# A change to a kernel

A Trainium2 kernel in Tile. Each change is traced through the code before it is run; then its result is given, and at the end why.

## The inputs

From the reference program:

~~~python
D_MODEL = 1024
BATCH = 1
SEQ = 2048
DEPTH = 2
DEC_BATCH = 8
DEC_SEQ = 4
PAST_LEN = 16384
PAGE_SIZE = 128
N_MIXERS = 2
N_ATTN_LAYERS = (DEPTH + 1) // 2
N_LRU_LAYERS = DEPTH // 2
N_HEADS = 8
N_KV_HEADS = 2
HEAD_DIM = D_MODEL // N_HEADS
ATTN_WIDTH = N_HEADS * HEAD_DIM
KV_WIDTH = N_KV_HEADS * HEAD_DIM
N_IDX_HEADS = 16
IDX_DIM = 64
TOPK_MAX = 256
ROPE_THETA = 500000.0
ROT_FRAC = 4
Q_BLOCK = 128
ATTN_SPLITS = (ATTN_WIDTH, KV_WIDTH, KV_WIDTH, N_IDX_HEADS * IDX_DIM, IDX_DIM, N_IDX_HEADS, ATTN_WIDTH)
IN_A = sum(ATTN_SPLITS)
LRU_WIDTH = D_MODEL
N_LRU_BLOCKS = 4
LRU_BLOCK = LRU_WIDTH // N_LRU_BLOCKS
CONV_W = 4
LRU_C = 8.0
EPS = 1e-6
POOL_SLACK = 1.25
kernel_name = "hybrid_dsa_rglru_adaln_step"
F32 = jnp.float32
~~~

The reference program's inputs, by name, type and shape:

~~~text
x_prompt: float32 [1, 2048, 1024]
x_sample: float32 [8, 4, 1024]
cache_k: float32 [1, 1280, 128, 2, 128]
cache_v: float32 [1, 1280, 128, 2, 128]
cache_idx_k: float32 [1, 1280, 128, 64]
state_conv: float32 [1, 8, 3, 1024]
state_h: float32 [1, 8, 1024]
page_table: int32 [8, 128]
c_prompt: float32 [1, 1024]
c_sample: float32 [8, 1024]
norm_g: float32 [2, 1024]
ada_w: float32 [2, 1024, 3072]
ada_b: float32 [2, 3072]
attn_w_in: float32 [1, 1024, 3664]
attn_q_norm: float32 [1, 128]
attn_k_norm: float32 [1, 128]
attn_w_out: float32 [1, 1024, 1024]
lru_w_in: float32 [1, 1024, 2048]
lru_conv_w: float32 [1, 4, 1024]
lru_conv_b: float32 [1, 1024]
lru_w_a: float32 [1, 4, 256, 256]
lru_b_a: float32 [1, 1024]
lru_w_x: float32 [1, 4, 256, 256]
lru_b_x: float32 [1, 1024]
lru_lam: float32 [1, 1024]
lru_w_out: float32 [1, 1024, 1024]
~~~

## The kernel

This version passes the check below. Parts that the changes do not touch are left out, as marked.

~~~python
import math
from contextlib import ExitStack
import numpy as np
import concourse.bass as bass
import concourse.tile as tile
from concourse import mybir
from concourse._compat import with_exitstack
F32 = mybir.dt.float32
F32R = mybir.dt.float32r
BF16 = mybir.dt.bfloat16
I32 = mybir.dt.int32
U32 = mybir.dt.uint32
# ... lines 13 to 15 left out
PSUM = bass.MemoryType.PSUM
DRAM = bass.MemoryType.DRAM
P = 128
D = 1024
S = 2048
NT = S // P
KT = D // P
H = 8
HD = 128
IH = 16
ID = 64
NB = 8
TD = 4
RS = NB * TD
# ... lines 30 to 33 left out
NEG = -1.0e30
# ... lines 35 to 47 left out
def _inv_cdf(p):
    lo, hi = -12.0, 12.0
    for _ in range(200):
# ... lines 51 to 56 left out
def _constants():
    c = {}
    r = np.arange(P)
    c["ident"] = np.eye(P, dtype=np.float32)
    c["causal"] = np.where(r[None, :] <= r[:, None], 0.0, NEG).astype(np.float32)
    z = np.zeros((P, NT), np.float32)
    cf = np.zeros((P, NT), np.float32)
    for t in range(2 * P, S):
# ... lines 65 to 74 left out
    c["s_nm"] = np.where((r[:, None] < 4) & (j4[None, :] < r[:, None]), NEG, 0.0).astype(np.float32)
# ... lines 76 to 82 left out
    for row in range(RS):
# ... lines 84 to 89 left out
    for order in (
        ["ident", "causal", "tk_z", "tk_c", "tk_h", "iota9"],
        ["s_lt", "s_nm", "s_rt", "s_slot", "iota256", "sel0", "s_e9", "one9"],
    ):
        at, cols = {}, 0
# ... lines 95 to 100 left out
_ROPE_P = np.ascontiguousarray(
    _rope_table(np.arange(S)).reshape(NT, P, 64).transpose(1, 0, 2).reshape(P, NT * 64)
)
_ROPE_S = np.ascontiguousarray(np.tile(_rope_table(PAST + np.arange(TD)), (NB, 1)))
# ... lines 105 to 111 left out
def rope(k, eng, z, nh, d, tab, tmp_pool, rows=P):
# ... lines 113 to 115 left out
    t1 = tmp_pool.tile([P, nh, r], F32, tag=f"rp1_{nh * r}", name="rp1")[:rows]
    t2 = tmp_pool.tile([P, nh, r], F32, tag=f"rp2_{nh * r}", name="rp2")[:rows]
# ... lines 118 to 135 left out
def rstd(k, pool, ss, n, rows, cols, tag):
    ms = pool.tile([P, cols], F32, tag=f"ms_{tag}", name="ms")[:rows]
    rs = pool.tile([P, cols], F32, tag=f"rs_{tag}", name="rs")[:rows]
    k.nc.vector.tensor_scalar(ms, ss, 1.0 / n, EPS, ALU.mult, ALU.add)
    k.nc.gpsimd.tensor_tensor(rs, ms, k.mhalf[:rows, :cols], ALU.pow)
# ... lines 141 to 146 left out
def setup(k, ctx, tc):
# ... lines 148 to 159 left out
    nc.vector.tensor_copy(k.ident_r, k.ident)
# ... lines 161 to 169 left out
def cond_t(k, pool, pps):
# ... lines 171 to 174 left out
    nc.scalar.activation(c, c, AF.Silu, bias=0.0, scale=1.0)
    ps = pps.tile([P, 512], F32, tag="z", name="cps")
    for j in range(KT):
        nc.tensor.transpose(ps[:, j * 16 : j * 16 + 9], c[:, j * P : (j + 1) * P], k.ident[:9, :9])
# ... lines 179 to 182 left out
def ada(k, li, pool, wpool, pps):
# ... lines 184 to 186 left out
    for part, name in ((1, "s"), (0, "b"), (2, "gate")):
        for half in range(2):
# ... lines 189 to 196 left out
            rows = pool.tile([41, 512], F32, tag="mrow", name="mrow")
            nc.vector.tensor_tensor(rows, ps[:41, :], ab, ALU.add)
            if name == "s":
                g = pool.tile([41, 512], F32, tag="grow", name="grow")
                nc.scalar.dma_start(g, dram_ap(k.a["norm_g"], li * D + n0, [[0, 41], [1, 512]]))
                nc.vector.scalar_tensor_tensor(rows, rows, k.one9[:41], g, ALU.add, ALU.mult)
            sl = slice(n0, n0 + 512)
            pb = pps.tile([P, 512], F32, tag="z", name="bps")
            nc.tensor.matmul(pb[:RS], k.s_e9[:41, :], rows, start=True, stop=True)
# ... lines 206 to 209 left out
            nc.tensor.matmul(pb[:1], k.sel0[:41, 0:1], rows, start=True, stop=True)
# ... lines 211 to 213 left out
def make_h(k, x, s, b, pool, pps, tpool, eng):
# ... lines 215 to 217 left out
    nc.scalar.activation(h, x, AF.Square, bias=0.0, scale=1.0, accum_out=ss)
# ... lines 219 to 223 left out
    for c in range(2):
        ps = pps.tile([P, 4, P], F32, tag="tr", name="htr")
        for j in range(4):
            nc.tensor.transpose(ps[:, j, :], h[:, (4 * c + j) * P : (4 * c + j + 1) * P], k.ident)
        split_ps(k, hi[:, 4 * c : 4 * c + 4, :], lo[:, 4 * c : 4 * c + 4, :], ps)
    return hi, lo
def load_w(k, src, row_stride, c0, w, wpool, engs, base=0):
    nc = k.nc
    out = []
    for kk in range(0, KT, 2):
# ... lines 234 to 239 left out
        out.append((hi, lo))
# ... lines 241 to 244 left out
    mm(ps, ah, bh, start=start, stop=False)
    mm(ps, ah, bl, start=False, stop=False)
    mm(ps, al, bh, start=False, stop=stop)
def evac_in(k, gi, i, ps, pool, eng):
# ... lines 249 to 251 left out
    rows = slice(i * P, (i + 1) * P)
    if gi == 0:
# ... lines 254 to 257 left out
        nc.scalar.activation(aw, w, AF.Abs, bias=0.0, scale=1.0 / 32.0)
        sg = k.sg_all[:, i, :]
        nc.vector.tensor_scalar(sg, w, 0.0, 2.0, ALU.is_ge, ALU.mult)
        nc.vector.tensor_scalar(sg, sg, -1.0, None, ALU.add)
        rope(k, eng, z, 1, ID, tab, pool)
        nc.sync.dma_start(k.o["ik_prompt"][rows, :], z[:, 0, :])
        off, n = G0 - a, b - G0
    elif gi in (1, 2):
# ... lines 266 to 272 left out
    elif gi in (3, 4, 5):
# ... lines 274 to 276 left out
        if gi == 3:
            nc.scalar.dma_start(k.o["v_prompt"][rows, :], z[:, 2:4, :].rearrange("p h d -> p (h d)"))
        sq = pool.tile([P, nh, HD], F32, tag="sq", name="sq", bufs=1)
        nc.scalar.activation(sq, z[:, :nh, :], AF.Square, bias=0.0, scale=1.0)
# ... lines 281 to 287 left out
        if gi == 3:
            nc.sync.dma_start(k.o["k_prompt"][rows, :], z[:, :nh, :].rearrange("p h d -> p (h d)"))
# ... lines 290 to 295 left out
    nc.scalar.activation(g[:, :n], ps[:, off : off + n], AF.Silu, bias=0.0, scale=1.0)
    c0 = a + off - G0
    nc.scalar.dma_start(k.g_d[i][:, c0 : c0 + n], g[:, :n])
def sample_h(k, li, x, pool, pps, tag):
    nc = k.nc
    ss = pool.tile([P, 2], F32, tag="sh_ss", name="sh_ss")
    for half in range(2):
        junk = pool.tile([P, 512], F32, tag="u", name="junk")
        nc.scalar.activation(junk[:RS], x[half], AF.Square, bias=0.0, scale=1.0, accum_out=ss[:RS, half : half + 1])
# ... lines 305 to 314 left out
    ps = pps.tile([P, KT, RS], F32, tag="tr", name="shps")
    for j in range(KT):
        nc.tensor.transpose(ps[:, j, :], x[j // 4][:, j % 4 * P : (j % 4 + 1) * P], k.ident[:RS, :RS])
# ... lines 318 to 325 left out
    ps = pst[:RS, :]
# ... lines 327 to 331 left out
def sample_evac(k, gi, ps, pool):
# ... lines 333 to 341 left out
    elif gi in (1, 2):
# ... lines 343 to 346 left out
    elif gi in (3, 4, 5):
# ... lines 348 to 353 left out
        nc.scalar.activation(sq, z[:, :nh, :], AF.Square, bias=0.0, scale=1.0)
# ... lines 355 to 371 left out
    nc.scalar.activation(g[:, :n], ps[:, off : off + n], AF.Silu, bias=0.0, scale=1.0)
    c0 = a + off - G0
    nc.sync.dma_start(k.sg_d[:, c0 : c0 + n], g[:, :n])
def sample_scores(k, pool, pps):
    nc = k.nc
    V = nc.vector
# ... lines 378 to 381 left out
    ps = pps.tile([P, 512], F32, tag="st", name="ptps")
    nc.tensor.transpose(ps[:, 0:8], ptf, k.ident[:8, :8])
    V.tensor_copy(k.pages, ps[:, 0:8])
    idx = pool.tile([P, 8, NB], I32, tag="s_idx", name="s_idx", bufs=1)
# ... lines 386 to 391 left out
    for o in range(2):
        for m in range(8):
            c0 = (2 * m + o) * ID
            nc.tensor.transpose(qps[:, o, m, :], qf[:, c0 : c0 + 2 * ID], k.ident[:RS, :RS])
    bd = pool.tile([P, NB, 2, TD, IH], F32, tag="bd", name="bd", bufs=1)
    V.memset(bd, 0.0)
    for par in range(2):
        pr = slice(par * 64, par * 64 + 64)
# ... lines 400 to 408 left out
    V.tensor_tensor(
        wm, k.s_w.unsqueeze(1).to_broadcast([RS, RS, IH]), k.ident[:RS, :RS].unsqueeze(2).to_broadcast([RS, RS, IH]), ALU.mult
    )
    ps = pps.tile([P, 512], F32, tag="st", name="s_wps")
    nc.tensor.matmul(ps, k.ones128[:RS], wm.rearrange("p r h -> p (r h)"), start=True, stop=True)
    wb = pool.tile([P, NB, TD * IH], F32, tag="s_wb", name="s_wb", bufs=1)
    V.tensor_copy(wb.rearrange("p b c -> p (b c)"), ps)
    ps = pps.tile([P, 512], F32, tag="st", name="s_kps")
    nc.tensor.transpose(ps[:ID, 0:RS], k.s_ki[:, 0, :], k.ident[:RS, :RS])
    kn = pool.tile([ID, RS], F32, tag="s_kn", name="s_kn", bufs=1)
    V.tensor_copy(kn, ps[:ID, 0:RS])
    ps = pps.tile([P, 512], F32, tag="sd", name="s_nps")
    for b in range(NB):
# ... lines 422 to 429 left out
    V.tensor_tensor(sn3, sn3, k.s_nm[:TD].unsqueeze(1).to_broadcast([TD, NB, TD]), ALU.add)
    rows = bass.AP(tensor=k.a["cache_idx_k"].tensor, offset=0, ap=[[1024, 1280 * 8], [1, 1024]])
    for b in range(NB):
        for e in range(8):
            raw = pool.tile([P, 1024], F32, tag="s_raw", name="s_raw")
            nc.gpsimd.indirect_dma_start(
                out=raw, out_offset=None, in_=rows, in_offset=bass.IndirectOffsetOnAxis(ap=idx[:, e, b : b + 1], axis=0)
            )
            for g in range(2):
                tp = pps.tile([P, 4, P], F32, tag="st", name="s_tp")
                for j in range(4):
                    nc.tensor.transpose(tp[:, j, :], raw[:, (g * 4 + j) * P : (g * 4 + j + 1) * P], k.ident)
# ... lines 442 to 455 left out
def sample_threshold(k, pool, pps):
    nc = k.nc
    V = nc.vector
    u, cand, m, f, keep = (pool.tile([P, RS], I32, tag=f"st_{x}", name=f"st_{x}", bufs=1) for x in "ucmfk")
    cnt = pool.tile([P, RS], F32, tag="st_cnt", name="st_cnt", bufs=1)
    cn = pool.tile([TD, RS], F32, tag="st_cn", name="st_cn", bufs=1)
    junk = pool.tile([P, P], BF16, tag="st_junk", name="st_junk", bufs=1)
# ... lines 463 to 470 left out
    def total(op, ps):
        V.tensor_tensor(cn, k.SN, fT[:TD], op)
        V.tensor_tensor(cnt[:TD], cnt[:TD], cn, ALU.add)
        nc.tensor.matmul(ps[:, 0:RS], k.ones128, cnt, start=True, stop=True)
        return ps[:, 0:RS]
    def count(op, ps):
        for r in range(RS):
            V.tensor_scalar(junk, k.SC[:, r, :], fT[:, r : r + 1], None, op, ALU.add, accum_out=cnt[:, r : r + 1])
        return total(op, ps)
    def count_top(op, ps):
        V.tensor_tensor(ge, C, fT.unsqueeze(2).to_broadcast([P, RS, 16]), op)
        V.tensor_reduce(cnt, ge, AX.X, ALU.add)
        return total(op, ps)
    def bisect(counter, ps):
        V.memset(u, 0)
        for bit in range(31, -1, -1):
            V.tensor_scalar(cand, u, top if bit == 31 else 1 << bit, None, ALU.bitwise_or)
            to_float(cand)
            V.tensor_scalar(keep, counter(ALU.is_ge, ps), TOPK - 0.5, None, ALU.is_ge)
# ... lines 490 to 494 left out
    ps = pps.tile([P, 512], F32, tag="sd", name="st_ps")
# ... lines 496 to 498 left out
    for hf in range(2):
        V.tensor_tensor(full[:, hf, :], C[:, :, hf * 8 + 7], fT, ALU.is_ge)
# ... lines 501 to 511 left out
    V.tensor_scalar(k.s_need, count(ALU.is_gt, ps4), -1.0, float(TOPK), ALU.mult, ALU.add)
def sample_select(k, pool, pps):
    nc = k.nc
    V = nc.vector
    def t32(name, n=1, dt=F32):
        return pool.tile([P, RS * n], dt, tag=f"ss_{name}", name=f"ss_{name}", bufs=1)
    thr, need = k.sT, k.s_need
    mnew = pool.tile([TD, RS, TD], F32, tag="ss_mnew", name="ss_mnew", bufs=1)
    V.tensor_tensor(
        mnew, k.SN.unsqueeze(2).to_broadcast([TD, RS, TD]), k.ident[:TD, :TD].unsqueeze(1).to_broadcast([TD, RS, TD]), ALU.mult
    )
    new = t32("new", 4)
    ps = pps.tile([P, 512], F32, tag="st", name="ss_nps")
# ... lines 525 to 528 left out
    fl = pool.tile([P, NB], I32, tag="ss_fl", name="ss_fl", bufs=1)
    pc, ph = (pool.tile([P, NB], F32, tag=f"ss_p{x}", name=f"ss_p{x}", bufs=1) for x in "ch")
# ... lines 531 to 536 left out
    for j, x in ((P, ph), (P + 1, pc)):
        V.tensor_copy(R[:, :, j].rearrange("p (b t) -> p b t", t=TD), x.unsqueeze(2).to_broadcast([P, NB, TD]))
# ... lines 539 to 542 left out
    for q in range(4):
        rr = slice(q * HR, (q + 1) * HR)
# ... lines 545 to 547 left out
        V.tensor_tensor(gt, x, bc, ALU.is_gt)
# ... lines 549 to 559 left out
        V.tensor_tensor(rank, rank, need[:, rr].unsqueeze(2).to_broadcast([P, HR, P]), ALU.is_le)
# ... lines 561 to 572 left out
    V.tensor_tensor(ngt3, new3, thr.unsqueeze(2).to_broadcast([P, RS, TD]), ALU.is_gt)
    V.tensor_tensor(neq3, new3, thr.unsqueeze(2).to_broadcast([P, RS, TD]), ALU.is_equal)
    V.tensor_tensor(run, need, teq, ALU.subtract)
    ok = t32("ok")
    for j in range(TD):
        V.scalar_tensor_tensor(ok, run, 0.5, neq3[:, :, j], ALU.is_ge, ALU.mult)
# ... lines 579 to 585 left out
    V.tensor_tensor(ms[:, :RS].rearrange("p (b t) -> p b t", t=TD), npast.rearrange("p (b t) -> p b t", t=TD), rt.to_broadcast([P, NB, TD]), ALU.mult)
    V.tensor_reduce(k.s_np, ms[:, :RS].rearrange("p (b t) -> p b t", t=TD), AX.X, ALU.add)
    V.tensor_scalar(ngt, ngt, -1.0, -NEG, ALU.add, ALU.mult)
    for j in range(TD):
        m4 = ms[:, :RS].rearrange("p (b t) -> p b t", t=TD)
        V.tensor_tensor(m4, ngt3[:, :, j].rearrange("p (b t) -> p b t", t=TD), rt.to_broadcast([P, NB, TD]), ALU.mult)
# ... lines 592 to 594 left out
    for r in range(RS):
        ge = pool.tile([P, 256], F32, tag="ss_ge", name="ss_ge")
        oh = pool.tile([P, 256], BF16, tag="ss_oh", name="ss_oh")
        V.tensor_scalar(ge, k.iota256, base[:, r : r + 1], None, ALU.is_ge)
        V.scalar_tensor_tensor(oh, k.iota256, cum[:, r : r + 1], ge, ALU.is_lt, ALU.mult)
        ps = pps.tile([P, 2, 256], F32, tag="sd", name="ss_ohps")
        for hf in range(2):
            nc.tensor.matmul(ps[:, hf, 0:130], oh[:, hf * P : (hf + 1) * P], R[:, r, :], start=True, stop=True)
        junk = pool.tile([P, P], BF16, tag="ss_junk", name="ss_junk", bufs=1)
        for hf in range(2):
            V.tensor_scalar(junk, ps[:, hf, 0:P], k.s_slot[:, hf : hf + 1], None, ALU.is_le, ALU.add, accum_out=tok[:, hf, r : r + 1])
# ... lines 606 to 610 left out
def sample_attend(k, pool, pps):
    nc = k.nc
    V = nc.vector
    scale = HD ** -0.5
    tr = {}
    for name, src in (("q", k.sq_d), ("g", k.sg_d)):
        ps = pps.tile([P, H, RS], F32, tag="st", name="sa_tp")
        for half in range(2):
            row = pool.tile([P, 512], F32, tag="sa_kT", name="sa_row")[:RS]
            nc.sync.dma_start(row, src[:, half * 512 : half * 512 + 512])
            for h in range(4):
                nc.tensor.transpose(ps[:, half * 4 + h, :], row[:, h * HD : (h + 1) * HD], k.ident[:RS, :RS])
        t = pool.tile([P, H, RS], F32, tag=f"sa_{name}T", name=f"sa_{name}T", bufs=1)
# ... lines 624 to 627 left out
    ps = pps.tile([P, 2, RS], F32, tag="st", name="sa_knp")
    for kv in range(2):
        nc.tensor.transpose(ps[:, kv, :], kn[:, kv, :], k.ident[:RS, :RS])
# ... lines 631 to 636 left out
    for b in range(NB):
        vs = {}
        bt = slice(b * TD, b * TD + TD)
# ... lines 640 to 642 left out
        s_ps = [pps.tile([P, 512], F32, tag="sd", name="sa_s") for _ in range(2)]
# ... lines 644 to 646 left out
        for t in range(TD):
            r = b * TD + t
            ktp = pps.tile([P, 2, 2, P], F32, tag="st", name="sa_ktp")
            for hf in range(2):
# ... lines 651 to 656 left out
                for kv in range(2):
                    nc.tensor.transpose(ktp[:, kv, hf, :], kr[:, kv * HD : (kv + 1) * HD], k.ident)
# ... lines 659 to 665 left out
        row = pool.tile([P, 2, 260], F32, tag="sa_r", name="sa_r")
        mask = pool.tile([P, 256], F32, tag="sa_m", name="sa_m", bufs=1)
        V.tensor_scalar(mask, k.iota256, k.s_np[:, b : b + 1], NEG, ALU.is_ge, ALU.mult)
        mx = pool.tile([P, 2], F32, tag="sa_mx", name="sa_mx")
        sm = pool.tile([P, 2], F32, tag="sa_sm", name="sa_sm")
        for kv in range(2):
            V.tensor_tensor(row[:, kv, 0:256], s_ps[kv][:, 0:256], mask, ALU.add)
            V.tensor_tensor(row[:, kv, 256:260], s_ps[kv][:, 256:260], k.s_new[:, b, :], ALU.add)
        V.tensor_reduce(mx, row, AX.X, ALU.max)
        V.tensor_scalar(mx, mx, -scale, None, ALU.mult)
        for kv in range(2):
            nc.scalar.activation(row[:, kv, :], row[:, kv, :], AF.Exp, bias=mx[:, kv : kv + 1], scale=scale, accum_out=sm[:, kv : kv + 1])
# ... lines 678 to 681 left out
        for kv in range(2):
            for hf in range(2):
                nc.tensor.transpose(pp[:, kv, hf, :], row[:, kv, hf * P : (hf + 1) * P], k.ident)
            nc.tensor.transpose(pn[:TD, kv, :], row[:, kv, 256:260], k.ident)
# ... lines 686 to 704 left out
        for kv in range(2):
            nc.tensor.transpose(ot[:, kv].rearrange("p t h -> p (t h)"), o[:, kv, :], k.ident)
# ... lines 707 to 713 left out
def phase_a(k):
    nc, tc = k.nc, k.tc
    with ExitStack() as es:
        pool = es.enter_context(tc.tile_pool(name="a_w", bufs=2))
        sp = es.enter_context(tc.tile_pool(name="a_s", bufs=1, side="right"))
        k.sT = sp.tile([P, RS], F32, tag="sT", name="sT")
        k.s_need = sp.tile([P, RS], F32, tag="s_need", name="s_need")
        k.pages = sp.tile([P, NB], F32, tag="pages", name="pages")
        k.ones128 = sp.tile([P, P], F32, tag="ones128", name="ones128")
        nc.gpsimd.memset(k.ones128, 1.0)
        k.s_rows = sp.tile([P, 2, RS], I32, tag="s_rows", name="s_rows")
        k.s_np = sp.tile([P, NB], F32, tag="s_np", name="s_np")
        k.s_new = sp.tile([P, NB, TD], F32, tag="s_new", name="s_new")
        k.s_ki = sp.tile([RS, 1, ID], F32, tag="s_ki", name="s_ki")
        k.s_w = sp.tile([RS, IH], F32, tag="s_w", name="s_w")
        wpool = es.enter_context(tc.tile_pool(name="a_wt", bufs=4))
        bc = es.enter_context(tc.tile_pool(name="a_bc", bufs=1))
        pps = es.enter_context(tc.tile_pool(name="a_ps", bufs=2, space=PSUM))
# ... lines 732 to 743 left out
        with tc.tile_pool(name="a_ada", bufs=2) as ap:
# ... lines 745 to 756 left out
        with tc.tile_pool(name="a_sc", bufs=2, side="right") as scp:
# ... lines 758 to 763 left out
        with tc.tile_pool(name="a_st", bufs=2, side="right") as ssp:
            sample_threshold(k, ssp, pps)
        with tc.tile_pool(name="a_ss", bufs=1, side="right") as ssp:
# ... lines 767 to 770 left out
        for hf in range(2):
            hs = []
            if hf == 1:
                with tc.tile_pool(name="a_ada1", bufs=1, side="right") as ap:
                    ada(k, 1, ap, wpool, pps)
                    with tc.tile_pool(name="a_sa", bufs=2, side="right") as ssp:
                        sample_attend(k, ssp, pps)
            for i in range(hf * half, (hf + 1) * half):
                x = pool.tile([P, D], F32, tag="x", name="x")
                nc.sync.dma_start(x, k.a["x_prompt"][i * P : (i + 1) * P, :])
                hs.append(make_h(k, x, s_bc, b_bc, pool, pps, tpool, nc.vector if hf else nc.gpsimd))
            for gi, (a, b) in enumerate(GROUPS):
# ... lines 783 to 785 left out
                for n in range(half):
                    i = hf * half + n
                    ps = pps.tile([P, 512], F32, tag="z", name="zps")
                    for kk in range(KT):
                        hi, lo = hs[n]
# ... lines 791 to 797 left out
def widths(n):
    out = []
    at = 0
    while n - at > 512:
        w = 384 if n - at == 640 else 512
        out.append((at, w))
        at += w
    out.append((at, n - at))
    return out
def prep_keys(k, kt, pool, pd):
    nc = k.nc
    rows = slice(kt * P, (kt + 1) * P)
    kv = pool.tile([P, 2, HD], F32, tag="kload", name="kload")
    nc.sync.dma_start(kv, k.o["k_prompt"][rows, :].rearrange("p (h d) -> p h d", h=2))
    nc.scalar.dma_start(k.v_sb[kt], k.o["v_prompt"][rows, :])
    ik = pool.tile([P, 2, ID], F32, tag="ikload", name="ikload")
    for j in range(2):
        nc.sync.dma_start(ik[:, j, :], k.o["ik_prompt"][rows, :])
    ps = pd.tile([P, 4, P], F32, tag="dots", name="kps")
    for j in range(2):
        nc.tensor.transpose(ps[:, j, :], kv[:, j, :], k.ident)
    nc.tensor.transpose(ps[:, 2, :], ik.rearrange("p a d -> p (a d)"), k.ident)
    kc = slice(kt * P, (kt + 1) * P)
# ... lines 821 to 831 left out
    ps = pd.tile([P, 4, P], F32, tag="dots", name="qips")
# ... lines 833 to 836 left out
def indexer(k, tiles, scores, pool, spool, pd):
    nc = k.nc
    units = [(qt, c, w) for qt in tiles for c, w in widths((qt + 1) * P)]
    qT, sc = {}, {}
    todo = [(qt, hh) for qt in tiles for hh in range(4)]
# ... lines 842 to 845 left out
    def head(u, h):
        qt, c, w = units[u]
        if qt not in sc:
            sc[qt] = spool.tile([P, S], F32, tag="score", name="score")
            scores.append(sc[qt])
        acc = sc[qt][:, c : c + w]
        q = qT[qt, h // 4][:, h % 4, :]
        ps = pd.tile([P, 512], F32, tag="dots", name="dots")
        nc.tensor.matmul(ps[:, :w], q, k.ki_hi[:, c : c + w], start=True, stop=False)
        nc.tensor.matmul(ps[:, :w], q, k.ki_lo[:, c : c + w], start=False, stop=True)
        eng, tag, bufs = (nc.gpsimd, "relu_g", 2) if h < GP_HEADS else (nc.vector, "relu", 3)
        r = pool.tile([P, 512], F32, tag=tag, name="relu", bufs=bufs)
        nc.scalar.activation(r[:, :w], ps[:, :w], AF.Relu, bias=0.0, scale=1.0)
# ... lines 859 to 870 left out
    for u, (qt, c, w) in enumerate(units):
        for n, h in enumerate(range(GP_HEADS, IH)):
# ... lines 873 to 883 left out
def topk(k, tiles, scores, pool, mpool, spool):
    nc = k.nc
    V = nc.vector
    G = len(tiles)
# ... lines 888 to 891 left out
    for j, qt in enumerate(tiles):
        n = min(512, qt * P)
        V.bn_stats(st[:, j, :], scores[j][:, :n])
# ... lines 895 to 897 left out
    t0, t1 = tiles[0], tiles[-1] + 1
    V.tensor_tensor(sl, sd, k.tk_c[:, t0:t1], ALU.mult)
    cur = pool.tile([P, 2, G], F32, tag="tk_cur", name="tk_cur")
    T, cnt = cur[:, 0, :], cur[:, 1, :]
    V.tensor_tensor(T, sd, k.tk_z[:, t0:t1], ALU.mult)
    V.tensor_tensor(T, T, mv[:, :, 0], ALU.add)
    lo = pool.tile([P, 2, G], F32, tag="tk_lo", name="tk_lo")
    hi = pool.tile([P, 2, G], F32, tag="tk_hi", name="tk_hi")
    V.memset(lo, 0.0)
    V.memset(lo[:, 1, :], 1.0e9)
    V.memset(hi, 0.0)
    V.memset(hi[:, 1, :], -1.0e9)
# ... lines 910 to 921 stand in the diff
        V.copy_predicated(lo, up.to_broadcast([P, 2, G]), cur)
        V.copy_predicated(hi, dn.to_broadcast([P, 2, G]), cur)
        V.scalar_tensor_tensor(tn, cnt, mid, sl, ALU.subtract, ALU.mult)
        V.tensor_tensor(tn, tn, T, ALU.add)
        V.tensor_tensor(den, lo[:, 1, :], hi[:, 1, :], ALU.subtract)
        V.reciprocal(rec, den)
        V.scalar_tensor_tensor(fr, lo[:, 1, :], mid, rec, ALU.subtract, ALU.mult)
        V.tensor_tensor(dh, hi[:, 0, :], lo[:, 0, :], ALU.subtract)
        V.tensor_tensor(fr, fr, dh, ALU.mult)
        V.tensor_tensor(fr, fr, lo[:, 0, :], ALU.add)
        V.tensor_scalar(br[:, 0, :], den, 1.0e8, None, ALU.is_lt)
        V.copy_predicated(tn, br[:, 0, :], fr)
        V.tensor_scalar(e, cnt, mid, None, ALU.subtract)
        V.tensor_tensor(e, e, e, ALU.mult)
# ... lines 936 to 977 stand in the diff
    u, cand, m, f, keep = (pool.tile([P, G], I32, tag=f"tx_{x}", name=f"tx_{x}", bufs=1) for x in "ucmfk")
    cnt = pool.tile([P, G], F32, tag="tx_cnt", name="tx_cnt", bufs=1)
    V.memset(u, 0)
    top = -(1 << 31)
    def to_float(src):
        V.tensor_scalar(m, src, 31, None, ALU.arith_shift_right)
        V.tensor_scalar(m, m, -1, top, ALU.bitwise_xor, ALU.bitwise_or)
        V.tensor_tensor(f, src, m, ALU.bitwise_xor)
    for bit in range(31, -1, -1):
        V.tensor_scalar(cand, u, top if bit == 31 else 1 << bit, None, ALU.bitwise_or)
        to_float(cand)
# ... lines 989 to 1011 stand in the diff
    q = pool.tile([P, 4, HD], F32, tag="qload", name="qload")
    nc.sync.dma_start(q, k.q_d[qt][:, cols].rearrange("p (h d) -> p h d", d=HD))
    u = Ctx()
    u.qt, u.kv, u.mask, u.cols = qt, kv, mask, cols
    u.g = pool.tile([P, 512], F32, tag="gload", name="gload")
    nc.sync.dma_start(u.g, k.g_d[qt][:, cols])
    ps = pps.tile([P, 4, P], F32, tag="t", name="qps")
    for j in range(4):
        nc.tensor.transpose(ps[:, j, :], q[:, j, :], k.ident)
    u.qh = pool.tile([P, 4, P], F32R, tag="qTh", name="qTh")
    u.ql = pool.tile([P, 4, P], F32R, tag="qTl", name="qTl")
    split_ps(k, u.qh, u.ql, ps)
    u.sums = pool.tile([P, 4], F32, tag="sums", name="sums")
    return u
def attend_scores(k, u, j, pool, spool, pqk):
# ... lines 1027 to 1033 stand in the diff
        mm3(k, s[:, :w], (u.qh[:, j, :], u.ql[:, j, :]), (k.kT_hi[:, u.kv, c : c + w], k.kT_lo[:, u.kv, c : c + w]), True, True)
        nm = pool.tile([P, 1], F32, tag="mx", name="mx", bufs=4)
        nc.vector.tensor_tensor_reduce(
            sp[:, c : c + w], s[:, :w], u.mask[:, c : c + w], 1.0, -3.0e38 if mx is None else mx, ALU.add, ALU.max, nm
        )
        mx = nm
    neg = pool.tile([P, 1], F32, tag="neg", name="neg", bufs=4)
    nc.gpsimd.tensor_scalar(neg, mx, -scale, 0.0, ALU.mult, ALU.add)
    nc.scalar.activation(sp[:, :L], sp[:, :L], AF.Exp, bias=neg, scale=scale, accum_out=u.sums[:, j : j + 1])
    return sp
def attend_values(k, u, j, sp, pool, pps, po):
# ... lines 1045 to 1047 left out
    for k0 in range(0, u.qt + 1, 4):
        n = min(4, u.qt + 1 - k0)
        pt_ps = pps.tile([P, 4, P], F32, tag="t", name="pt_ps")
        for i in range(n):
            nc.tensor.transpose(pt_ps[:, i, :], sp[:, (k0 + i) * P : (k0 + i + 1) * P], k.ident)
# ... lines 1053 to 1059 left out
    if j == 3:
# ... lines 1061 to 1063 left out
        for h in range(4):
            c = slice(h * HD, (h + 1) * HD)
            nc.vector.scalar_tensor_tensor(og[:, c], u.o[:, h, :], rs[:, h : h + 1], u.g[:, c], ALU.mult, ALU.mult)
        nc.scalar.dma_start(k.o_d[u.qt][:, u.cols], og)
def phase_b(k):
    nc, tc = k.nc, k.tc
    with ExitStack() as es:
        pool = es.enter_context(tc.tile_pool(name="b_w", reuse_waits="tile", bufs=2))
        kp = es.enter_context(tc.tile_pool(name="b_k", reuse_waits="tile", bufs=1))
        spool = es.enter_context(tc.tile_pool(name="b_s", reuse_waits="tile", bufs=4))
        mpool = es.enter_context(tc.tile_pool(name="b_m", reuse_waits="tile", bufs=4))
        pd = es.enter_context(tc.tile_pool(name="b_pd", reuse_waits="tile", bufs=3, space=PSUM))
        pqk = es.enter_context(tc.tile_pool(name="b_pqk", reuse_waits="tile", bufs=2, space=PSUM))
        pps = es.enter_context(tc.tile_pool(name="b_pt", reuse_waits="tile", bufs=2, space=PSUM))
        po = es.enter_context(tc.tile_pool(name="b_po", reuse_waits="tile", bufs=1, space=PSUM))
        k.kT_hi = kp.tile([P, 2, S], F32R, tag="kT_hi", name="kT_hi")
        k.kT_lo = kp.tile([P, 2, S], F32R, tag="kT_lo", name="kT_lo")
        k.ki_hi = kp.tile([P, S], F32R, tag="ki_hi", name="ki_hi")
        k.ki_lo = kp.tile([P, S], F32R, tag="ki_lo", name="ki_lo")
        k.v_sb = [kp.tile([P, 256], F32, tag=f"v{i}", name=f"v{i}") for i in range(NT)]
        def run(tiles, masks):
            todo = [(qt, kv, mk) for qt, mk in zip(tiles, masks) for kv in range(2)]
            units = [attend_unit(k, *todo[0], pool, pps)]
            last = None
            for n in range(4 * len(todo)):
                u = units[n // 4]
                sp = attend_scores(k, u, n % 4, pool, spool, pqk)
                if n % 4 == 2 and n // 4 + 1 < len(todo):
                    units.append(attend_unit(k, *todo[n // 4 + 1], pool, pps))
                if last:
                    attend_values(k, *last, pool, pps, po)
                last = (u, n % 4, sp)
# ... lines 1096 to 1098 left out
        def merge(*parts):
            at = [[0, n, total] for n, (_, total) in enumerate(parts) if total]
# ... lines 1101 to 1108 left out
        masks = []
        for qt in (0, 1):
            mk = mpool.tile([P, S], BF16, tag="mask", name="mask")
            if qt:
                nc.gpsimd.memset(mk[:, :P], 0.0)
            nc.gpsimd.tensor_copy(mk[:, qt * P : (qt + 1) * P], k.causal)
            masks.append(mk)
        ready = 0
        scores = None
        before = None
# ... lines 1119 to 1125 stand in the diff
                parts.append((run(*before), 8 * sum(t + 1 for t in before[0])))
            old = scores
            if gi + 1 < len(groups):
                for i in range(ready, groups[gi + 1][-1] + 1):
                    prep_keys(k, i, pool, pd)
                ready = max(ready, groups[gi + 1][-1] + 1)
                scores = []
                n = sum(4 * w for t in groups[gi + 1] for _, w in widths((t + 1) * P))
# ... lines 1134 to 1146 stand in the diff
    srcs = [
        (k.a["lru_conv_w"], 0), (k.a["lru_conv_w"], D), (k.a["lru_conv_w"], 2 * D), (k.a["lru_conv_w"], 3 * D),
        (k.a["lru_conv_b"], 0), (k.a["lru_b_a"], 0), (k.a["lru_b_x"], 0), (k.a["lru_lam"], 0),
    ]
    for j, (t, off) in enumerate(srcs):
        nc.sync.dma_start(rows[:, j, :], dram_ap(t, off, [[P, 8], [1, P]]))
    ps = pps.tile([P, 512], F32, tag="t", name="lcps")
    for j in range(8):
        nc.tensor.transpose(ps[:, j * 8 : j * 8 + 8], rows[:, j, :], k.ident[:8, :8])
    cols = k.lp.tile([P, 8, 8], F32, tag="lcols", name="lcols")
    nc.vector.tensor_copy(cols, ps[:, :64].rearrange("p (j f) -> p j f", f=8))
    k.cw = [cols[:, j, :] for j in range(4)]
    k.cb = cols[:, 4, :]
    k.hba = k.lp.tile([P, 8], F32, tag="hba", name="hba")
    k.hbx = k.lp.tile([P, 8], F32, tag="hbx", name="hbx")
    nc.vector.tensor_scalar(k.hba, cols[:, 5, :], 0.5, None, ALU.mult)
    nc.vector.tensor_scalar(k.hbx, cols[:, 6, :], 0.5, None, ALU.mult)
    lam = cols[:, 7, :]
    e = pool.tile([P, 8], F32, tag="lam_e", name="lam_e")
    nc.scalar.activation(e, lam, AF.Abs, bias=0.0, scale=1.0)
    nc.scalar.activation(e, e, AF.Exp, bias=0.0, scale=-1.0)
    den = pool.tile([P, 8], F32, tag="lam_d", name="lam_d")
    nc.vector.tensor_scalar(den, e, 2.0, None, ALU.add)
    nc.vector.reciprocal(den, den)
    y = pool.tile([P, 8], F32, tag="lam_y", name="lam_y")
    nc.vector.tensor_tensor(y, e, den, ALU.mult)
    w = pool.tile([P, 8], F32, tag="lam_w", name="lam_w")
    nc.vector.tensor_tensor(w, y, y, ALU.mult)
    acc = pool.tile([P, 8], F32, tag="lam_a", name="lam_a")
    nc.vector.tensor_scalar(acc, w, 1.0 / 17.0, 1.0 / 15.0, ALU.mult, ALU.add)
    for n in (13, 11, 9, 7, 5, 3, 1):
        nc.vector.tensor_tensor(acc, acc, w, ALU.mult)
        nc.vector.tensor_scalar(acc, acc, 1.0 / n, None, ALU.add)
    nc.vector.tensor_tensor(acc, acc, y, ALU.mult)
    m = pool.tile([P, 8], F32, tag="lam_m", name="lam_m")
    nc.vector.tensor_scalar(m, lam, -1.0, 0.0, ALU.mult, ALU.max)
    nc.vector.tensor_scalar(acc, acc, 4.0, None, ALU.mult)
    k.ql = k.lp.tile([P, 8], F32, tag="ql", name="ql")
    nc.vector.scalar_tensor_tensor(k.ql, m, 2.0, acc, ALU.mult, ALU.add)
# ... lines 1186 to 1190 left out
        for dt, tag, bufs in ((F32, "wraw", 5), (F32R, "whi", 10), (F32R, "wlo", 10))
# ... lines 1192 to 1198 left out
def to_T(k, src, act, n, pps):
    nc = k.nc
    hi, lo = act
    for c in range(2):
        ps = pps.tile([P, 4, P], F32, tag="tr", name="tps")
        for j in range(4):
            nc.tensor.transpose(ps[:, j, :], src[:, (4 * c + j) * P : (4 * c + j + 1) * P], k.ident)
        split_ps(k, hi[:, 4 * c : 4 * c + 4, n * P : (n + 1) * P], lo[:, 4 * c : 4 * c + 4, n * P : (n + 1) * P], ps)
def sample_out(k, li, ps, half, x, y, pool):
    nc = k.nc
    sl = slice(half * 512, half * 512 + 512)
    g = pool.tile([P, 512], F32, tag="u", name="so_g")
    nc.sync.dma_start(g[:RS], k.s_ada[li, "gate"][:, sl])
    nc.vector.tensor_tensor(g[:RS], ps[:RS, :], g[:RS], ALU.mult)
# ... lines 1213 to 1225 stand in the diff
    nc.vector.tensor_copy(k.s_h0, ps[:, :, 24:32])
def sample_lru(k, nb, ps_in, gemm_gate, pool):
    nc = k.nc
    V = nc.vector
    def t(name, dt=F32):
        return pool.tile([P, 2, RS], dt, tag=f"sl_{name}", name=f"sl_{name}", bufs=1)
    gg, xc, r, i, rc = (t(x) for x in ("gg", "xc", "r", "i", "rc"))
    xh, xl = t("xh", F32R), t("xl", F32R)
    fs = slice(nb * 2, nb * 2 + 2)
    nc.scalar.activation(gg, ps_in[:, 1], AF.Tanh, bias=0.0, scale=0.5)
# ... lines 1236 to 1246 left out
    for j in range(2):
        f = nb * 2 + j
        fc = slice(f, f + 1)
        nc.scalar.activation(r[:, j, :], ps_ri[:, 0, j, :], AF.Tanh, bias=k.hba[:, fc], scale=0.5)
        nc.scalar.activation(i[:, j, :], ps_ri[:, 1, j, :], AF.Tanh, bias=k.hbx[:, fc], scale=0.5)
        nc.scalar.activation(r[:, j, :], r[:, j, :], AF.Tanh, bias=k.ql[:, fc], scale=k.ql[:, fc])
    V.tensor_scalar(rc, r, 1.0, None, ALU.add)
    V.reciprocal(rc, rc)
    nc.scalar.activation(r, r, AF.Sqrt, bias=0.0, scale=1.0)
# ... lines 1256 to 1270 left out
def sample_state_out(k, pool, pps):
    nc = k.nc
    co = pool.tile([P, D], F32, tag="row", name="se_co", bufs=4)
    ho = pool.tile([P, D], F32, tag="row", name="se_ho", bufs=4)
    for f in range(KT):
        ps = pps.tile([P, 512], F32, tag="z", name="seps")
        ce = pool.tile([P, 24], F32, tag="se_c", name="se_c")
        nc.vector.tensor_copy(ce.rearrange("p (b j) -> p b j", j=3), k.s_xb[:, f, :, 4:7])
        nc.tensor.transpose(ps[:24, 0:P], ce, k.ident)
        nc.tensor.transpose(ps[:NB, P : 2 * P], k.s_h0[:, f, :], k.ident)
        nc.vector.tensor_copy(co[:24, f * P : (f + 1) * P], ps[:24, 0:P])
        nc.vector.tensor_copy(ho[:NB, f * P : (f + 1) * P], ps[:NB, P : 2 * P])
    nc.sync.dma_start(k.o["conv_sample"], co[:24])
    nc.sync.dma_start(k.o["h_sample"], ho[:NB])
def phase_c(k):
    nc, tc = k.nc, k.tc
    V = nc.vector
    with ExitStack() as es:
        one = es.enter_context(tc.tile_pool(name="c_1", bufs=1))
# ... lines 1290 to 1297 left out
        k.s_xb = one.tile([P, KT, NB, 7], F32, tag="s_xb", name="s_xb")
# ... lines 1299 to 1310 left out
        def row_gemm(act, weight, half, sample):
            ps = [px.tile([P, 512], F32, tag="zo", name="ops") for _ in range(4)]
            pss = pz.tile([P, 512], F32, tag="z", name="sops") if sample else None
            for kk in range(KT):
# ... lines 1315 to 1317 left out
                for n in range(4):
                    sl = slice(n * P, (n + 1) * P)
# ... lines 1320 to 1326 left out
                o = pool.tile([P, D], F32, tag="row", name="o", bufs=4)
# ... lines 1328 to 1330 left out
        def out_proj(ch, act):
            tiles = [ch * 4 + n for n in range(4)]
            if ch == 0:
                s_x = [pool.tile([P, 515], F32, tag="xb", name="s_x")[:RS, :512] for _ in range(2)]
                for half in range(2):
                    nc.sync.dma_start(s_x[half], k.a["x_sample"][:, half * 512 : half * 512 + 512])
            x1 = [pool.tile([P, D], F32, tag="row", name="x1", bufs=4) for _ in tiles]
            for half in range(2):
                sl = slice(half * 512, half * 512 + 512)
                ps, pss = row_gemm(act, k.a["attn_w_out"], half, k.ogT if ch == 0 else None)
                with tc.high_priority(offset=AHEAD):
                    for n, i in enumerate(tiles):
# ... lines 1343 to 1353 left out
        def norm(ch, act, x1):
            for n, x in enumerate(x1):
                nc.scalar.dma_start(k.x1_d[ch * 4 + n], x)
                junk = pool.tile([P, D], BF16, tag="junk", name="junk", bufs=1)
                ss = pool.tile([P, 1], F32, tag="ss", name="ss")
                nc.scalar.activation(junk, x, AF.Square, bias=0.0, scale=1.0, accum_out=ss)
# ... lines 1360 to 1363 left out
        def lru(ch, nb, hT, uT):
            sample = ch == 0
            sps = px.tile([P, 2, 2, 2, RS], F32, tag="zo", name="sps") if sample else None
            def columns(part):
                ps = [pz.tile([P, 512], F32, tag="z", name="zps") for _ in range(2)]
# ... lines 1369 to 1381 left out
            for j, ps in enumerate(columns(0)):
# ... lines 1383 to 1388 left out
                nc.scalar.activation(xc, xb[:, 3:515], AF.Identity, bias=k.cb[:, f : f + 1], scale=k.cw[3][:, f : f + 1])
# ... lines 1390 to 1395 left out
                xcs.append((xc, xh, xl))
            for ps in columns(1):
                th = pool.tile([P, 512], F32, tag="th", name="thg")
                nc.scalar.activation(th, ps, AF.Tanh, bias=0.0, scale=0.5)
                g = pool.tile([P, 512], F32, tag="gg", name="gg", bufs=2)
                V.scalar_tensor_tensor(g, th, 1.0, ps, ALU.add, ALU.mult)
                gs.append(g)
            if nb == 3 and ch + 1 < NC:
                nxt.append(load_o(ch + 1))
            wg = [
                load_split(k, wpool, dram_ap(k.a[n], nb * 65536, [[256, P], [P * 256, 2], [1, 256]]), q)
                for q, n in enumerate(("lru_w_a", "lru_w_x"))
# ... lines 1408 to 1416 left out
            for j in range(2):
                f = nb * 2 + j
                fc = slice(f, f + 1)
                th = []
                for q, hb in ((0, k.hba), (1, k.hbx)):
# ... lines 1422 to 1424 left out
                    nc.scalar.activation(t, ps, AF.Tanh, bias=hb[:, fc], scale=0.5)
                    th.append(t)
                xc = xcs[j][0]
                u = pool.tile([P, 512], F32, tag="u", name="u")
                nc.scalar.activation(u, th[0], AF.Tanh, bias=k.ql[:, fc], scale=k.ql[:, fc])
# ... lines 1430 to 1432 left out
                nc.scalar.activation(u, u, AF.Sqrt, bias=0.0, scale=1.0)
# ... lines 1434 to 1445 left out
        def lru_out(ch, half, uT):
            sl = slice(half * 512, half * 512 + 512)
# ... lines 1448 to 1462 left out
        NC = S // 512
# ... lines 1464 to 1481 left out
        ps = ptr.tile([P, 4, P], F32, tag="tr", name="endps")
        for r in range(3):
            nc.tensor.transpose(ps[:8, r, :], tail[:, :, r], k.ident)
        nc.tensor.transpose(ps[:8, 3, :], hst, k.ident)
# ... lines 1486 to 1500 left out
_INS = [
    "x_prompt", "x_sample", "cache_k", "cache_v", "cache_idx_k", "state_conv", "state_h", "page_table",
# ... lines 1503 to 1505 left out
_SHAPES = {
    "x_prompt": (S, D), "x_sample": (RS, D), "c_prompt": (1, D), "c_sample": (NB, D),
    "cache_k": (1280 * 128, 256), "cache_v": (1280 * 128, 256), "cache_idx_k": (1280 * 128, 64),
}
_OUTS = [
    ("y_prompt", (S, D), (1, S, D)), ("y_sample", (RS, D), (NB, TD, D)),
    ("k_prompt", (S, 256), (1, 1, S, 2, HD)), ("v_prompt", (S, 256), (1, 1, S, 2, HD)),
    ("ik_prompt", (S, ID), (1, 1, S, ID)),
    ("k_sample", (RS, 256), (1, NB, TD, 2, HD)), ("v_sample", (RS, 256), (1, NB, TD, 2, HD)),
    ("ik_sample", (RS, ID), (1, NB, TD, ID)),
    ("conv_prompt", (3, D), (1, 1, 3, D)), ("h_prompt", (1, D), (1, 1, D)),
    ("conv_sample", (NB * 3, D), (1, NB, 3, D)), ("h_sample", (NB, D), (1, NB, D)),
]
def kernel(**inputs):
# ... lines 1520 to 1531 left out
    for name, shape, _ in _OUTS:
# ... lines 1533 to 1536 left out
    return tuple(r.results[0][f"out_{name}"].reshape(shape) for name, _, shape in _OUTS)
~~~

## The check

Each version is built for the chip and then run in the instruction-level simulator with its race detector on. The run must end, and the outputs must be finite and agree with the reference within bounds. A version can fail by a data race, a semaphore race, a deadlock, NaN or inf, wrong values, a read of memory that it has not written, or a refusal by the build. The simulator fills memory that was never written with NaN and refuses most reads of bytes that still belong to an earlier tile. Tile gives a tile its slot at its first write; tiles of one tag take their slots in the order in which the code first writes them, while other ready work may be reordered; a deadlock over slots is found when the kernel is built. The race detector takes semaphore waits and drains, with what follows from them, as order. Queue order serves between TensorE's matmuls and transposes, except in the row-tile case below; on another engine it does not order a compute instruction's write after an earlier compute instruction's read, whatever the distance. It also counts as data races, when nothing orders them, two engines on one PSUM bank and 32-partition quadrant, reads included; two matmuls from different row tiles of one tiling mode into one bank and quadrant; and two Pool instructions in which different Q7 cores both read or both write the same 16 partitions, the cores being counted from each operand's start partition. A wait on an engine's compute instruction covers its earlier compute instructions. Most reads of SBUF or PSUM bytes last written under another tensor's name are refused, padding included.

## Change 1, to the kernel above

~~~diff
--- before.py
+++ after.py
@@ -910,12 +910,12 @@
     mid = TOPK - 3.5
     up, dn, br, bad = (pool.tile([P, 1, G], I32, tag=f"tk_{x}", name=f"tk_{x}") for x in ("up", "dn", "br", "bad"))
     den, rec, fr, dh, tn, e = (small(x) for x in ("den", "rec", "fr", "dh", "tn", "e"))
-    junk = pool.tile([P, S], BF16, tag="tk_junk", name="tk_junk", bufs=1)
+    masks = [mpool.tile([P, S], BF16, tag="mask", name="mask") for _ in tiles]
     sgn = small("sgn")
     for _ in range(TK_ROUNDS - 1):
         for j, qt in enumerate(tiles):
             L = (qt + 1) * P
-            nc.scalar.activation(junk[:, :L], scores[j][:, :L], AF.Sign, bias=T[:, j : j + 1], scale=-1.0, accum_out=sgn[:, j : j + 1])
+            nc.scalar.activation(masks[j][:, :L], scores[j][:, :L], AF.Sign, bias=T[:, j : j + 1], scale=-1.0, accum_out=sgn[:, j : j + 1])
         V.scalar_tensor_tensor(cnt, sgn, -0.5, k.tk_h[:, t0:t1], ALU.mult, ALU.add)
         V.tensor_scalar(up[:, 0, :], cnt, mid, None, ALU.is_ge)
         V.tensor_scalar(dn[:, 0, :], cnt, mid, None, ALU.is_lt)
@@ -936,42 +936,45 @@
         V.tensor_scalar(bad[:, 0, :], e, 14.0, None, ALU.is_gt)
         V.copy_predicated(T, bad[:, 0, :], tn)
     r, r1, tf, tx, ok = (small(x) for x in ("r", "r1", "tf", "tx", "ok"))
-    masks = []
     for j, qt in enumerate(tiles):
         L = (qt + 1) * P
-        y = spool.tile([P, S], F32, tag="tk_y", name="tk_y", bufs=1)
-        V.tensor_scalar(junk[:, :L], scores[j][:, :L], T[:, j : j + 1], None, ALU.is_ge, ALU.add, accum_out=cnt[:, j : j + 1])
-        V.scalar_tensor_tensor(y[:, :L], junk[:, :L], NEG, scores[j][:, :L], ALU.mult, ALU.add)
+        mk = masks[j][:, :L]
+        V.tensor_scalar(mk, scores[j][:, :L], T[:, j : j + 1], None, ALU.is_ge, ALU.add, accum_out=cnt[:, j : j + 1])
         rj, r1j = r[:, j : j + 1], r1[:, j : j + 1]
         V.tensor_scalar(rj, cnt[:, j : j + 1], -1.0, float(TOPK), ALU.mult, ALU.add)
         V.tensor_scalar(r1j, rj, 1.0, None, ALU.add)
         m9 = pool.tile([P, 9], F32, tag="tk_m9", name="tk_m9")
         V.tensor_copy(m9[:, 0:1], T[:, j : j + 1])
-        V.max(m9[:, 1:9], y[:, :L])
+        m16 = pool.tile([P, 2, 8], F32, tag="tk_m16", name="tk_m16")
+        for n, c in enumerate(range(0, L, S // 2)):
+            c = slice(c, min(L, c + S // 2))
+            y = spool.tile([P, S // 2], F32, tag="tk_y", name="tk_y", bufs=1)[:, : c.stop - c.start]
+            V.scalar_tensor_tensor(y, mk[:, c], NEG, scores[j][:, c], ALU.mult, ALU.add)
+            V.max(m9[:, 1:9] if L <= S // 2 else m16[:, n, :], y)
+        if L > S // 2:
+            V.max(m9[:, 1:9], m16.rearrange("p a b -> p (a b)"))
         pick = pool.tile([P, 9], F32, tag="tk_pick", name="tk_pick")
         V.scalar_tensor_tensor(pick, k.iota9, rj, m9, ALU.is_equal, ALU.mult, accum_out=tf[:, j : j + 1])
         V.scalar_tensor_tensor(pick, k.iota9, r1j, m9, ALU.is_equal, ALU.mult, accum_out=tx[:, j : j + 1])
-        mk = mpool.tile([P, S], BF16, tag="mask", name="mask")
-        V.tensor_scalar(mk[:, :L], scores[j][:, :L], tf[:, j : j + 1], NEG, ALU.is_lt, ALU.mult)
-        masks.append(mk)
+        V.tensor_scalar(mk, scores[j][:, :L], tf[:, j : j + 1], NEG, ALU.is_lt, ALU.mult)
     V.tensor_tensor(ok, tx, tf, ALU.is_lt)
     V.scalar_tensor_tensor(ok, r, 0.0, ok, ALU.is_ge, ALU.mult)
     V.scalar_tensor_tensor(ok, r, 7.0, ok, ALU.is_le, ALU.mult)
     nbad = small("nbad", w=1)
     V.tensor_reduce(nbad, ok, AX.X, ALU.add)
     V.tensor_scalar(nbad, nbad, -1.0, float(G), ALU.mult, ALU.add)
-    return masks, (nbad, junk, y)
-def topk_check(k, tiles, scores, masks, state, pool, pqk):
-    nc = k.nc
-    nbad, junk, y = state
+    return masks, nbad
+def topk_check(k, tiles, scores, masks, nbad, pool, spool, pqk):
+    nc = k.nc
     ps = pqk.tile([P, 512], F32, tag="s", name="flagps")
     nc.tensor.matmul(ps[0:1, 0:1], nbad, k.ones, start=True, stop=True)
     flag = pool.tile([1, 1], I32, tag="tk_flag", name="tk_flag")
     nc.vector.tensor_copy(flag, ps[0:1, 0:1])
     rv = nc.values_load(flag[0:1, 0:1], engines=[mybir.EngineType.DVE], min_val=0, max_val=P * len(tiles))
+    tmp = spool.tile([P, S // 2], F32, tag="tk_y", name="tk_y", bufs=1)
     with k.tc.If(rv > 0):
-        topk_exact(k, tiles, scores, masks, pool, junk, y)
-def topk_exact(k, tiles, scores, masks, pool, junk, tmp):
+        topk_exact(k, tiles, scores, masks, pool, tmp)
+def topk_exact(k, tiles, scores, masks, pool, tmp):
     nc = k.nc
     V = nc.vector
     G = len(tiles)
@@ -989,23 +992,28 @@
         for j, qt in enumerate(tiles):
             L = (qt + 1) * P
             V.tensor_scalar(
-                junk[:, :L], scores[j][:, :L], f.bitcast(F32)[:, j : j + 1], None, ALU.is_ge, ALU.add, accum_out=cnt[:, j : j + 1]
+                masks[j][:, :L], scores[j][:, :L], f.bitcast(F32)[:, j : j + 1], None, ALU.is_ge, ALU.add, accum_out=cnt[:, j : j + 1]
             )
         V.tensor_scalar(keep, cnt, TOPK - 0.5, None, ALU.is_ge)
         V.copy_predicated(u, keep, cand)
     to_float(u)
     T = f.bitcast(F32)
+    carry = pool.tile([P, 1], F32, tag="tx_carry", name="tx_carry", bufs=1)
     need = pool.tile([P, G], F32, tag="tx_need", name="tx_need", bufs=1)
     for j, qt in enumerate(tiles):
         L = (qt + 1) * P
         x, mk, t = scores[j][:, :L], masks[j][:, :L], T[:, j : j + 1]
-        V.tensor_scalar(junk[:, :L], x, t, None, ALU.is_gt, ALU.add, accum_out=cnt[:, j : j + 1])
+        V.tensor_scalar(mk, x, t, None, ALU.is_gt, ALU.add, accum_out=cnt[:, j : j + 1])
         V.tensor_scalar(need[:, j : j + 1], cnt[:, j : j + 1], -1.0, float(TOPK), ALU.mult, ALU.add)
         V.tensor_scalar(mk, x, t, None, ALU.is_equal)
-        V.tensor_tensor_scan(tmp[:, :L], mk, mk, 0.0, ALU.add, ALU.bypass)
-        V.scalar_tensor_tensor(tmp[:, :L], tmp[:, :L], need[:, j : j + 1], mk, ALU.is_le, ALU.mult)
-        V.scalar_tensor_tensor(tmp[:, :L], x, t, tmp[:, :L], ALU.is_gt, ALU.add)
-        V.tensor_scalar(mk, tmp[:, :L], -1.0, -NEG, ALU.add, ALU.mult)
+        for c in range(0, L, S // 2):
+            c = slice(c, min(L, c + S // 2))
+            y = tmp[:, : c.stop - c.start]
+            V.tensor_tensor_scan(y, mk[:, c], mk[:, c], carry if c.start else 0.0, ALU.add, ALU.bypass)
+            V.tensor_copy(carry, y[:, -1:])
+            V.scalar_tensor_tensor(y, y, need[:, j : j + 1], mk[:, c], ALU.is_le, ALU.mult)
+            V.scalar_tensor_tensor(y, x[:, c], t, y, ALU.is_gt, ALU.add)
+            V.tensor_scalar(mk[:, c], y, -1.0, -NEG, ALU.add, ALU.mult)
 def attend_unit(k, qt, kv, mask, pool, pps):
     nc = k.nc
     cols = slice(kv * 512, kv * 512 + 512)
@@ -1027,7 +1035,7 @@
     nc = k.nc
     L = (u.qt + 1) * P
     scale = HD ** -0.5
-    sp = spool.tile([P, S], F32, tag="sp", name="sp", bufs=2)
+    sp = spool.tile([P, S], F32, tag="sp", name="sp", bufs=3)
     mx = None
     for c, w in widths(L):
         s = pqk.tile([P, 512], F32, tag="s", name="s")
@@ -1119,7 +1127,7 @@
         now = (groups[0], masks)
         for gi, tiles in enumerate(groups):
             if gi:
-                masks, state = topk(k, tiles, scores, pool, mpool, spool)
+                masks, nbad = topk(k, tiles, scores, pool, mpool, spool)
                 now = (tiles, masks)
             parts = []
             if before:
@@ -1134,13 +1142,13 @@
                 parts.append((indexer(k, groups[gi + 1], scores, pool, spool, pd), n))
             merge(*parts)
             if gi:
-                topk_check(k, tiles, old, masks, state, pool, pqk)
+                topk_check(k, tiles, old, masks, nbad, pool, spool, pqk)
+            if gi == 3:
+                rows = spool.tile([P, S // 2], F32, tag="tk_y", name="lrows", bufs=1)
+                lru_consts(k, rows[:8].rearrange("p (a b) -> p a b", a=8), pool, pps)
+                rows = spool.tile([P, S // 2], F32, tag="tk_y", name="lrows", bufs=1)
+                sample_lru_state(k, rows[: NB * 4], pps)
             before = now
-            if gi == 3:
-                y = spool.tile([P, S], F32, tag="tk_y", name="lrows", bufs=1)
-                lru_consts(k, y[:8, :D].rearrange("p (a b) -> p a b", a=8), pool, pps)
-                y = spool.tile([P, S], F32, tag="tk_y", name="lrows", bufs=1)
-                sample_lru_state(k, y[: NB * 3].rearrange("p (a b) -> p a b", a=2), pps)
         merge((run(*before), 1))
 def lru_consts(k, rows, pool, pps):
     nc = k.nc
@@ -1213,13 +1221,11 @@
     nc.vector.tensor_tensor(y, g[:RS], x, ALU.add)
 def sample_lru_state(k, rows, pps):
     nc = k.nc
-    cs, hs = rows[:, 0, :], rows[:NB, 1, :]
-    nc.sync.dma_start(cs, k.a["state_conv"])
-    nc.sync.dma_start(hs, k.a["state_h"])
+    nc.sync.dma_start(rows[: NB * 3], k.a["state_conv"])
+    nc.sync.dma_start(rows[NB * 3 :], k.a["state_h"])
     ps = pps.tile([P, 512], F32, tag="t", name="slps")[:, : KT * 32].rearrange("p (f c) -> p f c", f=KT)
     for f in range(KT):
-        nc.tensor.transpose(ps[:, f, 0:24], cs[:, f * P : (f + 1) * P], k.ident[:24, :24])
-        nc.tensor.transpose(ps[:, f, 24:32], hs[:, f * P : (f + 1) * P], k.ident[:8, :8])
+        nc.tensor.transpose(ps[:, f, :], rows[:, f * P : (f + 1) * P], k.ident[:32, :32])
     k.s_old = k.lp.tile([P, KT, NB, 3], F32, tag="s_old", name="s_old")
     nc.vector.tensor_copy(k.s_old, ps[:, :, 0:24].rearrange("p f (b j) -> p f b j", j=3))
     k.s_h0 = k.lp.tile([P, KT, NB], F32, tag="s_h0", name="s_h0")
~~~

### Trace

1. The hunks in order.
- `topk` head: `junk` (tag `tk_junk`) goes. G tiles of tag `mask` are declared early, and the ScalarE `Sign` writes its dump into them.
- `topk` tail: the mask tile replaces `junk`; `tk_y` shrinks to [128,1024] fp32, one tile per chunk; new `m16`; `nbad` is returned alone.
- `topk_check`: a new `tmp` tile of tag `tk_y` is declared before `tc.If`.
- `topk_exact`: the mask is the dump; the scan is chunked with a new `carry` [128,1].
- `attend_scores`: `sp` bufs goes from 2 to 3.
- `phase_b`: new call signatures; `lrows` tiles are halved; the `gi == 3` block moves above `before = now`.
- `sample_lru_state`: both states load into one [32,1024] tile, with one transpose per f into PSUM tag `t`.

2. Space in pool `b_s` and `b_w`, per partition. `junk` frees 2048×2 = 4096 B. `tk_y` falls from 8192 to 4096 B. `sp` gains 2048×4 = 8192 B. `m16` adds 64 B × 2 bufs and `carry` adds 4 B before padding. The net is about +0.2 KiB. The full total cannot be formed, since the group list and several tiles are left out. The growth is small.

3. Slots of tag `mask` (`b_m`, bufs=4). Does the earlier first write close a cycle?
- Old first write: the final `is_lt` on VectorE in `topk`. New first write: the first `Sign` on ScalarE in the same `topk`.
- Code order is unchanged across groups: masks of groups[0], then `topk(gi)` for gi = 1, 2, and so on.
- At `topk(gi)`, `before` holds the masks of group gi-1. These are read by `run(*before)`, which is traced after `topk(gi)`. The masks of gi-2 were read by the `run` of iteration gi-1, traced earlier.
- So masks of gi-1 and gi are live together in both versions: 2+2 = 4 slots for pairs like `(0, 1)`. The `groups` line is left out.
- The new `Sign` needs the slots of gi-2, released after `attend_scores` of iteration gi-1 and `topk_check(gi-2)`. Neither reads anything from `topk(gi)`. Their `Exp` on ScalarE depends only on earlier-traced work.
- All masks of group gi are now taken in round 0, not one by one. Previously all of them were also written before `run(*before)` was traced, so the peak live count in trace order is the same. No new cycle forms.

4. Legality and order of the mask writes. `Sign` writes a bf16 SBUF tile, values -1/0/1, exact, and `sgn` comes from `accum_out`. Then VectorE `is_ge` rewrites `mk`, the chunk loop reads `mk[:, c]`, and `is_lt` rewrites it last. All accesses go to one pool tile, whose RAW, WAR and WAW edges Tile tracks. Only `[:, :L]` is written, and `attend_scores` reads `u.mask[:, c : c + w]` over `widths(L)`, inside L.

5. The chunk loop by hand, S//2 = 1024.
- qt = 2: L = 384, one chunk 0:384, `V.max` goes to `m9[:, 1:9]`. `m16` is declared and never touched, so it takes no slot and nothing reads it.
- qt = 7: L = 1024, `range(0,1024,1024)` gives one chunk, `L <= S // 2` holds, same path.
- qt = 8: L = 1152, chunks 0:1024 and 1024:1152. `m16[:, 0]` and `m16[:, 1]` are both written, 128 ≥ 8 elements in the short one, then the max of 16 goes to `m9`.
- qt = 15: L = 2048, two full chunks, n = 0, 1, inside shape [P,2,8].
- The eight largest of the row lie among the eight largest of each half, duplicates counted, so `m9[:, 1:9]` matches the old value.
- Each `y` is written and then read by `V.max` before the next `y` is written. One slot suffices.

6. The `tmp` tile and `tc.If`. Who first writes it? `V.tensor_tensor_scan(y, ...)` inside the branch. Its slot is shared with the `y` tiles of `topk(gi)`, whose last read is the `V.max` traced before the branch. The next users are `lrows` or the `y` of `topk(gi+1)`, traced after it. Could `topk(gi+1)` hold the slot while the branch needs it? Tiles of one tag are first written in code order, and `tmp` comes first. Before the change, `y` stayed live from `topk` to the check; now the slot is free in between, which loosens the constraint. If the branch is skipped, nothing reads `tmp`, and the next tile writes before it reads. Tiles `u`, `cand`, `cnt`, `need` are likewise first written inside the branch. How the builder places a slot of a tag used both inside and outside a branch is not printed; declaring `tmp` before `with k.tc.If` keeps its life in the outer scope. This stays a possible build refusal, not a shown one.

7. `topk_exact` values.
- The bisection overwrites `masks[j][:, :L]` 32 times. `run` on these masks is traced after `topk_check`, through `before = now`. Every tile's mask is rebuilt in the final loop, so nothing stale survives.
- `is_gt` into `mk` gives `cnt`; `is_equal` then overwrites `mk`.
- Chunk 0: `c.start` = 0, initial 0.0. `carry` is not read. `V.tensor_copy(carry, y[:, -1:])` saves the running count before `y` is overwritten.
- Chunk 1: initial is `carry`, an fp32 [128,1] SBUF operand at partition 0, as are both `mk` inputs. `mk[:, 1024:L]` still holds the equality flags, because chunk 0 rewrote only `mk[:, 0:1024]`.
- The count continues across the cut, at most 2048, exact in fp32. The signature of the scan is not printed, and the Trainium skill ("VectorE: DVE Perf Modes") speaks of a `tensor_tensor_scan` with a pointer scalar, so the form exists.

8. `sp` with three slots only removes slot waits; each `sp` is written over `widths(L)` before `Exp` reads `[:, :L]`.

9. `lru_consts`. `rows[:8]` is [8,1024], rearranged with a=8 to [8,8,128], equal to the old `y[:8, :D]`. Eight DMAs fill j = 0..7, and the transposes read them. Moving the block above `before = now` reorders no instruction.

10. `sample_lru_state`. `rows[: NB * 4]` is [32,1024]. `state_conv` fills partitions 0–23 and `state_h` fills `rows[24:]`, which is 24–31 of the 32-row view, shape [8,1024]. Is a start at partition 24 legal? It is a DMA destination, stepping partitions in dim 0. The engine read starts at partition 0: `transpose(ps[:, f, :], rows[:, f*P:(f+1)*P], k.ident[:32, :32])`, input [32,128], output [128,32] fp32. All 32 rows are written under this tile. For f = 0 columns 0:32, for f = 7 columns 224:256, inside one 2 KiB bank, all from row tile 0. Columns 0:24 feed `s_old` and 24:32 feed `s_h0`, both on VectorE, as before.

11. Weighing. No certain fault was found. The riskiest new accesses are the write of `tmp` inside the branch and the read of `carry`. The first is closed by the declaration before `tc.If` and the code order of tag `tk_y`; the second by `carry if c.start else 0.0` with the copy in chunk 0. Residual risks are a build refusal over space or the branch slot, then a slot deadlock. The forecast is a pass.

Verdict before the run: it passes the check (chance of passing: 72 in 100).

### Result

The version passed the check.

## Why change 1 passed

A near version failed with a data race:

~~~text
PsumBankConflict: PSUM bank conflict (core 0): PE WRITE(slps_18400) and the earlier PE WRITE(slps_18400) both use PSUM bank 6, partitions 0-31, and nothing orders them: the earlier instruction is PE instruction #6767 and engine PE is only synchronized with PE instructions through #6759. PSUM collision: two Tensor Engine matmuls from different row tiles (stationary operands at SBUF partitions 32 and 0, tiling mode 32x128) write the same PSUM bank quadrant (partitions 0-127 and 0-127) without ordering. The PE array runs different row tiles of one tiling mode concurrently; on trn2 this is NRT error 1004 (PSUM_COLLISION) at 4 or more fp32 columns per matmul and silently wrong sums at 1-2 columns [cut]
~~~

From that version to this one:

~~~diff
--- before.py
+++ after.py
@@ -1148,5 +1148,5 @@
                 lru_consts(k, rows[:8].rearrange("p (a b) -> p a b", a=8), pool, pps)
                 rows = spool.tile([P, S // 2], F32, tag="tk_y", name="lrows", bufs=1)
-                sample_lru_state(k, rows[: NB * 3], rows[32 : 32 + NB], pps)
+                sample_lru_state(k, rows[: NB * 4], pps)
             before = now
         merge((run(*before), 1))
@@ -1220,12 +1220,11 @@
     nc.vector.tensor_tensor(g[:RS], ps[:RS, :], g[:RS], ALU.mult)
     nc.vector.tensor_tensor(y, g[:RS], x, ALU.add)
-def sample_lru_state(k, cs, hs, pps):
-    nc = k.nc
-    nc.sync.dma_start(cs, k.a["state_conv"])
-    nc.sync.dma_start(hs, k.a["state_h"])
+def sample_lru_state(k, rows, pps):
+    nc = k.nc
+    nc.sync.dma_start(rows[: NB * 3], k.a["state_conv"])
+    nc.sync.dma_start(rows[NB * 3 :], k.a["state_h"])
     ps = pps.tile([P, 512], F32, tag="t", name="slps")[:, : KT * 32].rearrange("p (f c) -> p f c", f=KT)
     for f in range(KT):
-        nc.tensor.transpose(ps[:, f, 0:24], cs[:, f * P : (f + 1) * P], k.ident[:24, :24])
-        nc.tensor.transpose(ps[:, f, 24:32], hs[:, f * P : (f + 1) * P], k.ident[32:40, 32:40])
+        nc.tensor.transpose(ps[:, f, :], rows[:, f * P : (f + 1) * P], k.ident[:32, :32])
     k.s_old = k.lp.tile([P, KT, NB, 3], F32, tag="s_old", name="s_old")
     nc.vector.tensor_copy(k.s_old, ps[:, :, 0:24].rearrange("p f (b j) -> p f b j", j=3))
~~~

The place where the near version broke was `sample_lru_state`, where two states had to fit a halved `lrows` tile. The version holds because `rows[NB * 3 :]` puts `state_h` on partitions 24–31, directly below `state_conv`. One `nc.tensor.transpose(ps[:, f, :], rows[:, f * P : (f + 1) * P], k.ident[:32, :32])` per f then reads from partition 0, so all eight writes to the `slps` bank come from one row tile.

The near version passed `rows[32 : 32 + NB]` as `hs` and transposed it with `k.ident[32:40, 32:40]`, alternating with the `cs` transposes at partition 0. Its message names two PE writes of `slps_18400` in bank 6, with stationary operands at SBUF partitions 32 and 0. These are the `hs` and `cs` transposes; the message does not say which f.

The rule comes from the message and from the Trainium skill, "PSUM — Partial Sum Buffer": different row tiles of one tiling mode may not write one bank and quadrant at once, here even on disjoint columns, and queue order does not separate them. The two agree: error 1004 from 4 fp32 columns up, and these writes have 24 and 8. The original kernel also issued two transposes per f, protected by `hs = rows[:NB, 1, :]` starting at partition 0. Neither version is shown on a chip: not run.

The trace in hindsight. The forecast was right. Step 10 decided it: the read starts at partition 0, columns 0:256 lie in one bank, "all from row tile 0". No count or value in the trace is false, but steps 6 and 11 credit the declaration of `tmp` before `tc.If` with keeping its life outside the branch and closing that risk. Tile gives a tile its slot at its first write, which for `tmp` is the scan inside the branch, so the place of the declaration closes nothing; the code order of tag `tk_y` is the part of that argument that holds. Step 11 ranked `tmp` and `carry` as riskiest, above the transpose where the near version failed. Step 3 rested on the left-out `groups` line, step 2 on an unformed total, step 6 on unprinted builder behaviour, step 7 on an unprinted scan signature. The pass settles the doubts over space, `mask` slots, the branch slot of `tmp`, and whether the scan with `carry` builds. It does not show that the branch was taken, so the values of chunked `topk_exact` rest on step 7 alone.

To carry over. When a change repacks the SBUF inputs of small transposes or matmuls that write one PSUM tile, compare the start partitions of their operands: starts at 0 and 32 are different row tiles and, in one tiling mode, collide in a shared bank and quadrant unless something other than queue order separates them.
